# A change to a kernel

A Trainium2 kernel in Tile. Each change is traced through the code before it is run; then its result is given, and at the end why.

## The inputs

From the reference program:

~~~python
D_MODEL = 1024
BATCH = 1
SEQ = 1024
DEPTH = 1
PLE_DIM = 256
D_FF = 2816
EPS = 1e-6
GLA_HEADS = 4
GLA_DK = 128
GLA_DV = 256
GLA_LOWRANK = 16
GLA_TAU = 16.0
GLA_CHUNK = 64
DSA_HEADS = 8
DSA_LATENT = 128
IDX_HEADS = 8
IDX_DIM = 64
TOPK_MAX = 256
Q_BLOCK = 128
REL_BUCKETS = 32
REL_MAX_DIST = 128
IN_SIZES = (
    GLA_HEADS * GLA_DK,
    GLA_HEADS * GLA_DK,
    GLA_HEADS * GLA_DV,
    GLA_HEADS * GLA_DV,
    GLA_LOWRANK,
    DSA_HEADS * DSA_LATENT,
    DSA_LATENT,
    IDX_HEADS * IDX_DIM,
    IDX_DIM,
    IDX_HEADS,
    2 * D_MODEL,
)
D_IN = sum(IN_SIZES)
kernel_name = "gla_dsa_parallel_hybrid_macaron"
_drawn_inputs = setup_inputs
def setup_inputs(seed: int = 0) -> dict:
    key = jax.random.key(seed)
    ks = jax.random.split(key, 24)
    L, D, F = DEPTH, D_MODEL, D_FF
    def dense(k, shape, fan_in):
        return jax.random.normal(k, shape, jnp.float32) * (fan_in ** -0.5)
    def gain(k, shape):
        return 1.0 + 0.05 * jax.random.normal(k, shape, jnp.float32)
    return {
        "x": jax.random.normal(ks[0], (BATCH, SEQ, D), jnp.float32),
        "p": jax.random.normal(ks[1], (DEPTH, BATCH, SEQ, PLE_DIM), jnp.float32),
        "ffn1_norm": gain(ks[2], (L, D)),
        "ffn1_w_in": dense(ks[3], (L, D, 2 * F), D),
        "ffn1_w_out": dense(ks[4], (L, F, D), F),
        "mix_norm": gain(ks[5], (L, D)),
        "mix_w_in": dense(ks[6], (L, D, D_IN), D),
        "gla_alpha_w": dense(ks[7], (L, GLA_LOWRANK, GLA_HEADS * GLA_DK), GLA_LOWRANK),
        "gla_alpha_b": 0.1 * jax.random.normal(ks[8], (L, GLA_HEADS * GLA_DK), jnp.float32),
        "gla_out_norm": gain(ks[9], (L, GLA_HEADS * GLA_DV)),
        "gla_w_out": dense(ks[10], (L, GLA_HEADS * GLA_DV, D), GLA_HEADS * GLA_DV),
        "ckv_norm": gain(ks[11], (L, DSA_LATENT)),
        "dsa_w_out": dense(ks[12], (L, DSA_HEADS * DSA_LATENT, D), DSA_HEADS * DSA_LATENT),
        "rel_bias": 0.5 * jax.random.normal(ks[13], (REL_BUCKETS, DSA_HEADS), jnp.float32),
        "mix_w_out": dense(ks[14], (L, D, D), D),
        "ffn2_norm": gain(ks[15], (L, D)),
        "ffn2_w_in": dense(ks[16], (L, D, 2 * F), D),
        "ffn2_w_out": dense(ks[17], (L, F, D), F),
        "ple_norm": gain(ks[18], (L, D)),
        "ple_w_gate": dense(ks[19], (L, D, D), D),
        "ple_w_proj": dense(ks[20], (L, PLE_DIM, D), PLE_DIM),
        "final_norm": gain(ks[21], (D,)),
    }
def setup_inputs(seed=0):
    import zlib
    import numpy as np
    out = dict(_drawn_inputs(seed))
    spreads = {}
    factors = {'gla_alpha_b': 4.714,
     'gla_out_norm': 11.206,
     'ckv_norm': 8.0,
     'ffn2_norm': 3.299,
     'ple_norm': 55.328}
    for name, (base, spread) in spreads.items():
        noise = np.random.default_rng([zlib.crc32(name.encode()), seed]).standard_normal(out[name].shape)
        drawn = base * np.exp(spread * noise) if base else spread * noise
        out[name] = __import__('jax').numpy.asarray(drawn.astype(out[name].dtype))
    for name, factor in factors.items():
        out[name] = (out[name] * factor).astype(out[name].dtype)
    return out
~~~

## The kernel

This version passes the check below. Parts that the changes do not touch are left out, as marked.

~~~python
import collections
import math
from contextlib import ExitStack
import numpy as np
import concourse.bass as bass
import concourse.tile as tile
from concourse import mybir
F32 = mybir.dt.float32
FR = mybir.dt.float32r
U8 = mybir.dt.uint8
I32 = mybir.dt.int32
AF = mybir.ActivationFunctionType
# ... lines 13 to 17 left out
P = 128
T = 1024
KD = 8
NF = 22
KP = KD // 2
FP = NF // 2
WINDOWS = ((0, 4), (4, 8), (8, 11))
ORDER = (0, 1, 2, 3, 4, 5, 6, 7)
AHEAD = 4
# ... lines 27 to 29 left out
H = 4
# ... lines 31 to 35 left out
SIGNED = 6
# ... lines 37 to 40 left out
BANK = {1: 0, 6: 0, 7: 0, 4: 0, 5: 1, 3: 1, 2: 2}
G1, GM, G2, GP, GF, GO = (8 * i for i in range(6))
GAB, GCK, NG = 48, 52, 53
MISC, IQ, DKV, GQ, GK, GV, DQ, GR, GT = 0, 1, 5, 6, 10, 14, 22, 30, 38
def F(ap):
    return ap.bitcast(F32)
class Layer:
    def __init__(self, tc, a):
        self.tc, self.nc, self.a = tc, tc.nc, a
        self.pe = None
        self.te, self.ve, self.ac, self.pl = (_InOrder(tc, getattr(tc.nc, e)) for e in ("tensor", "vector", "scalar", "gpsimd"))
    def pool(self, name, bufs=1, side=None, space=None):
        kw = {}
        if space is not None:
            kw["space"] = space
        if space is not DRAM:
            kw["reuse_waits"] = "tile"
        if side is not None:
            kw["side"] = side
        cm = self.tc.tile_pool(name=name, bufs=bufs, **kw)
        return cm
    def unit(self, pool, tag, name, dtype=F32, bufs=None, shape=(P, T)):
        kw = {} if bufs is None else {"bufs": bufs}
        return pool.tile(list(shape), dtype, tag=tag, name=name, **kw)
    def banks(self, **tags):
        if self.pe is not None:
            self.pe.close()
        self.pe = ExitStack()
        self.pp = self.pe.enter_context(self.pool("ps" + "".join(tags), space=PSUM))
        self.tags = tags
        self.turn = {"d": 0, "s": 0}
    def psum(self, shape, dtype, tag=None, name=None):
        if tag in self.tags:
            return self.pp.tile(shape, dtype, tag=tag, name=name, bufs=self.tags[tag])
        more = {"d": "e", "s": "t"}[tag]
        own = {"d": 2, "s": 1}[tag]
        n = own + self.tags.get(more, 0)
        i = self.turn[tag]
        self.turn[tag] = (i + 1) % n
        if i < own:
            return self.pg.tile(shape, dtype, tag=tag, name=name, bufs=own)
        return self.pp.tile(shape, dtype, tag=more, name=name, bufs=self.tags[more])
    def raw(self, src, kt, small=None):
        if small is not None:
            raw = small.tile([P, kt * P], F32, tag="m", name="wr")
        else:
            raw = self.wp.tile([P, kt * P], F32, tag="wr", name="wr", bufs=4)
        self.nc.sync.dma_start(raw, src)
        return raw
    def weight(self, src, kt, small=None, ac=None, eng=None, raw=None):
        nc = self.nc
        if raw is None:
            raw = self.raw(src, kt, small)
        if small is not None:
            wh, wl = (small.tile([P, kt * P], FR, tag="m", name=n) for n in ("wh", "wl"))
        else:
            wh, wl = (self.wp.tile([P, kt * P], FR, tag="w", name=n, bufs=5) for n in ("wh", "wl"))
        (ac or nc.scalar).activation(wh, raw, AF.Copy)
        (eng or self.weng).tensor_tensor(wl, raw, F(wh), op=ALU.subtract)
        return wh, wl
    def dense(self, src, kt, xs, w=None, halves=(0, 1), te=None, mid=None, order=None):
        te = te or self.nc.tensor
        wh, wl = w or self.weight(src, kt)
        ps = {h: self.psum([P, 512], F32, tag="d", name="pd") for h in halves}
        for i, k in enumerate(order or range(kt)):
            self.column(te, ps, (wh, wl), k, xs[k], i == 0, i == kt - 1)
            if mid is not None and i == kt - 3:
                next(mid, None)
        return [(slice(h * 512, h * 512 + 512), ps[h]) for h in halves]
    def column(self, te, ps, w, k, x, first, last):
        (wh, wl), (xh, xl) = w, x
        ks = slice(k * P, (k + 1) * P)
        for ww, moving in ((wh, (xh, xl)), (wl, (xh,))):
            for h in ps:
                for v in moving:
                    te.matmul(ps[h], ww[:, ks], v[:, h * 512:h * 512 + 512],
                              start=first and ww is wh and v is xh, stop=last and ww is wl)
    def split(self, src, pool, tag, gain=None, ac=None, eng=None):
        ac, eng = ac or self.nc.scalar, eng or self.nc.vector
        xh = pool.tile([P, T], FR, tag=tag, name="xh")
        xl = pool.tile([P, T], FR, tag=tag, name="xl")
        if gain is None:
            ac.activation(xh, src, AF.Copy)
            eng.tensor_tensor(xl, src, F(xh), op=ALU.subtract)
        else:
            g = self.gains[:, gain:gain + 1]
            ac.activation(xh, src, AF.Copy, scale=g)
            eng.scalar_tensor_tensor(xl, src, g, F(xh), op0=ALU.mult, op1=ALU.subtract)
        return xh, xl
    def rfactor(self, ss, n, out, direct=True, c0=0, c1=8):
        for _ in self.rsteps(ss, n, out, self.nc.tensor, direct, c0, c1):
            pass
    def rsteps(self, ss, n, out, te, direct=True, c0=0, c1=8):
        nc = self.nc
        nb = c1 - c0
        r = self.rp.tile([P, 8], F32, tag="r8", name="r8", bufs=2)[:, :nb]
        for a in range(c0, c1, 4):
            pt = self.psum([P, 4, P], F32, tag="s", name="pstat")
            for c in range(4):
                te.transpose(pt[:, c, :], ss[:, (a + c) * P:(a + c + 1) * P], self.ident)
            nc.vector.tensor_reduce(r[:, a - c0:a - c0 + 4], pt, axis=AX.X, op=ALU.add)
        nc.vector.tensor_scalar(r, r, 1.0 / n, EPS, op0=ALU.mult, op1=ALU.add)
        nc.gpsimd.tensor_tensor(r, r, self.mhalf[:, :nb], op=ALU.pow)
        if direct:
            dg = ss[:, c0 * P:c1 * P]
            nc.vector.tensor_tensor(dg.rearrange("p (c t) -> p c t", c=nb),
                                    self.ident[:, None, :].broadcast_to([P, nb, P]),
                                    r[:, :, None].broadcast_to([P, nb, P]), op=ALU.mult)
            yield
            for a in range(0, nb * P, 512):
                ps = self.psum([P, 512], F32, tag="s", name="pr")
                te.matmul(ps, self.ones, dg[:, a:a + 512], start=True, stop=True)
                nc.scalar.activation(out[:, c0 * P + a:c0 * P + a + 512], ps, AF.Copy)
            return
        pt = self.psum([P, 512], F32, tag="s", name="pr")
        te.transpose(pt[:nb, :P], r, self.ident)
        rt = self.rp.tile([P, P], F32, tag="rt", name="rt", bufs=1)
        nc.vector.tensor_copy(rt[:nb, :], pt[:nb, :P])
        row = self.dr.tile([nb, P], F32, name="d_r")
        nc.sync.dma_start(row, rt[:nb, :])
        w = row[:, :]
        nc.sync.dma_start(out[:, c0 * P:c1 * P], bass.AP(w.tensor, w.offset, [[0, P], [1, nb * P]]))
    def products(self, a, w):
        jobs = [_Job(a[w + "i"][f], KP) for f in range(NF)]
# ... lines 165 to 178 stand in the diff
            self.loaded += 1
            for r, row in enumerate(((2, 1), (1, 1))):
                t = self.wp.tile([P, 1024], F32, tag="wr", name="wr", bufs=4)
                self.nc.sync.dma_start(t[:, :2 * j.n], j.src[r])
# ... lines 183 to 189 stand in the diff
        p, x, y, op = (
            (5, (2, 1), (2, 2), ALU.add), (6, 5, (1, 1), ALU.subtract),
            (3, (1, 2), 6, ALU.subtract), (7, (1, 1), (2, 1), ALU.subtract))[step]
# ... lines 193 to 199 stand in the diff
        self.ve.tensor_tensor(w[:, 1, :n], src, F(w[:, 0, :n]), op=ALU.subtract)
        return w
    def split7(self):
        job, q = self.next
        if job < len(self.jobs):
            j = self.jobs[job]
            self.ready.append(self.headrest(j.w[SEVEN[q]], j.n))
            self.next = (job, q + 1) if q < 6 else (job + 1, 0)
    def seven(self, job):
        j, ps = self.jobs[job], {}
        for q, p in enumerate(SEVEN):
            at = BANK[p]
            new = at not in ps
            if new:
                ps[at] = self.psum([P, 512], F32, tag="d", name="pd")
            w = self.ready.pop(0)
            for i in range(j.n // P):
                x = j.ops[p][i]
                for ww, half in ((0, 0), (0, 1), (1, 0)):
# ... lines 219 to 276 stand in the diff
        def source(p, j):
            t, h = {1: (hid[2 * j], lo), 2: (hid[2 * j + 1], lo), 3: (hid[2 * j + 1], hi), 5: (ts[2 * j], lo),
                    4: (ts[2 * j], hi), 6: (ts[2 * j + 1], lo), 7: (ts[2 * j + 1], hi)}[p]
            return t[:, h]
        def feed(wi):
# ... lines 282 to 293 stand in the diff
        def bring(n):
            for j in (2 * n, 2 * n + 1):
                H[j] = hp.tile([P, T], F32, tag="h", name="hr")
                nc.sync.dma_start(H[j], (keep or self.a["xT"])[j])
        us = {}
        def sums(f):
            b1, b2 = us.pop(f - 1), us.pop(f)
            ta, tb = (hp.tile([P, T], F32, tag="h", name="ts") for _ in range(2))
            self.later(f + 1, 2, lambda: (
                self.ve.tensor_tensor(ta[:, lo], b1[:, hi], b1[:, lo], op=ALU.subtract),
                self.pl.tensor_tensor(tb[:, hi], b2[:, hi], b1[:, hi], op=ALU.subtract)))
            self.later(f + 1, 4, lambda: self.ve.tensor_tensor(tb[:, lo], b2[:, hi], ta[:, lo], op=ALU.subtract))
            self.later(f + 1, 5, lambda: (
                self.pl.tensor_tensor(ta[:, hi], b2[:, lo], tb[:, lo], op=ALU.subtract),
                nc.sync.dma_start(ts[f - 1], ta), nc.sync.dma_start(ts[f], tb)))
        def hidden(f):
            g = pool.tile([P, T], F32, tag="t", name="g")
            u = us[f] = hp.tile([P, T], F32, tag="h", name="u")
            tt = self.ve.tensor_tensor
            def final(A):
                self.ve.scalar_tensor_tensor(u[:, lo], A, 0.5, g[:, lo], op0=ALU.mult, op1=ALU.mult)
                nc.sync.dma_start(hid[f], u)
                if f % 2:
                    sums(f)
            def done(p, ps):
                if p in (1, 5, 6):
                    t, h = {1: (g, lo), 5: (u, hi), 6: (g, hi)}[p]
                    self.ac.activation(t[:, h], ps, AF.Copy)
                elif p == 7:
                    tt(u[:, hi], u[:, hi], ps, op=ALU.add)
                    self.ac.activation(g[:, hi], g[:, hi], AF.Silu)
                    self.pl.tensor_tensor(g[:, hi], g[:, hi], R[:, hi], op=ALU.mult)
                elif p == 4:
                    self.ve.scalar_tensor_tensor(u[:, hi], u[:, hi], 0.5, g[:, hi], op0=ALU.mult, op1=ALU.mult)
                    self.ac.activation(g[:, lo], g[:, lo], AF.Silu)
                    self.pl.tensor_tensor(g[:, lo], g[:, lo], R[:, lo], op=ALU.mult)
                    self.later(f + 1, 1, lambda: final(ps))
                else:
                    h = lo if p == 2 else hi
                    tt(g[:, h], g[:, h], ps, op=ALU.add)
                    tt(g[:, h], g[:, h], R[:, h], op=ALU.mult)
            return done
        def added(n):
            def done(p, ps):
                i, h = {1: (0, lo), 5: (1, hi), 6: (0, hi), 3: (0, hi), 7: (1, hi), 2: (0, lo), 4: (1, lo)}[p]
# ... lines 339 to 408 stand in the diff
                    if q in (4, 6) and raws:
                        self.first.append(self.weight(None, KD, ac=self.ac, eng=self.ve, raw=raws.pop(0)))
# ... lines 411 to 439 stand in the diff
        cp = es.enter_context(self.pool("const"))
        self.rp = cp
        self.pg = es.enter_context(self.pool("psg", space=PSUM))
        self.dr = dr = es.enter_context(self.pool("dr", space=DRAM))
        self.weng = nc.vector
        d = {}
        for nm, n in (("h", 8), ("q", 4), ("k", 4), ("v", 8), ("sgr", 8), ("dq", 8), ("gate", 16),
                      ("og", 16), ("od", 16), ("hid", NF), ("h2", KD)):
            d[nm] = [dr.tile([P, T], F32, name=f"d_{nm}{i}") for i in range(n)]
        d["ts"] = [dr.tile([P, T], F32, name=f"d_ts{i}") for i in range(NF)]
        d["dkv"] = dr.tile([P, T], F32, name="d_dkv")
        d["bias"] = dr.tile([P, AH, 256], F32, name="d_bias")
        d["rel"] = dr.tile([AH, 384], F32, name="d_rel")
        self.banks(e=5)
        ew = ExitStack()
        self.wp = ew.enter_context(self.pool("w1", side="right"))
        ex = ExitStack()
        xp = ex.enter_context(self.pool("x", bufs=16, side="right"))
        ef = ExitStack()
        hp = _Tagged(ef.enter_context(self.pool("h1")), {"h": 8})
        fp = self.wsp = _Tagged(ef.enter_context(self.pool("f1")), {"xb": 12, "t": 3, "m": 7, "ws": 3})
# ... lines 461 to 472 stand in the diff
        nc.vector.memset(self.ones, 1.0)
        self.mhalf = cp.tile([P, 16], F32, name="mhalf")
        nc.vector.memset(self.mhalf, -0.5)
        hs, xs, R, rs = self.ffn(hs, G1, GM, d, None, fp, hp, xp, (a["wm"][MISC], a["wm"][IQ]))
        for j in range(KD):
            nc.sync.dma_start(d["h"][j], hs[j])
        ef.close()
        self.banks(e=2, t=3)
        ek = ExitStack()
        mk = ek.enter_context(self.pool("mk"))
        em = ExitStack()
        mv = em.enter_context(self.pool("mv"))
        self.mixer_in(xs, (R, rs), d, mk, mv)
        self.banks(qk=3, pv=1, t=1)
        ea = ExitStack()
        at = ea.enter_context(self.pool("at"))
        gates = self.project([(GT + i, d["gate"][i], AF.Sigmoid) for i in range(16)], xs, R, mv)
        self.weave(self.latent(d, mk, at), gates, LAT_SHARE)
        ea.close()
        em.close()
        ex.close()
        ek.close()
        self.banks(e=5)
        self.weng = nc.vector
        ex = ExitStack()
        xp = ex.enter_context(self.pool("x2", bufs=16, side="right"))
        ey = ExitStack()
        yp = ey.enter_context(self.pool("y", bufs=16))
        hp = _Tagged(ey.enter_context(self.pool("h2")), {"h": 8})
        em = ExitStack()
        mg = _Tagged(em.enter_context(self.pool("mg")), {"t": 3})
        hs = self.mixer_out(d, mg, xp, yp, hp)
        em.close()
        ex.close()
# ... lines 507 to 513 stand in the diff
                pj = self.unit(fp, "t", "pj")
                nc.sync.dma_start(pj, a["pT"][j])
                pxs.append(self.split(pj, fp, "xb"))
        hs, xs, R, rs = self.ffn(hs, G2, GP, d, d["h2"], fp, hp, yp, (a["wpg"][0], a["wpg"][1]), embedding)
        ss = self.unit(fp, "xb", "ss")
        Rf = self.unit(fp, "xb", "Rf")
        for half in range(2):
            cs = slice(half * 512, half * 512 + 512)
            def gate(n):
                return self.dense(a["wpg"][n], KD, xs, halves=(half,))[0][1]
            def proj(n, te=None):
                return self.dense(None, 2, pxs, w=self.weight(a["wpp"][n], 2, fp), halves=(half,), te=te)[0][1]
            done = []
            if half == 0:
                ws = [self.first.pop(0) for _ in range(2)]
                pgs = [{0: self.psum([P, 512], F32, tag="d", name="pd")} for _ in ws]
                for i, k in enumerate(ORDER[:6]):
                    self.column(self.te, pgs[0], ws[0], k, xs[k], i == 0, False)
                pps = [proj(0, self.te)]
                for i, k in enumerate(ORDER[:6]):
                    self.column(self.te, pgs[1], ws[1], k, xs[k], i == 0, False)
                pps.append(proj(1, self.te))
                for n in range(2):
                    for k in ORDER[6:]:
                        self.column(self.te, pgs[n], ws[n], k, xs[k], False, k == ORDER[-1])
                next(rs)
                pps.append(proj(2, self.te))
                pgs.append({0: self.dense(a["wpg"][2], KD, xs, halves=(0,), te=self.te, mid=rs)[0][1]})
                done = [(pp, pg[0]) for pp, pg in zip(pps, pgs)]
            for n in range(KD):
                pg, pp = done.pop(0)[::-1] if done else (gate(n), proj(n))
                t = self.unit(fp, "t", "t1")
                g, y = t[:, :512], t[:, 512:]
                nc.vector.tensor_tensor(g, pg, R[:, cs], op=ALU.mult)
                nc.scalar.activation(g, g, AF.Sigmoid)
                nc.vector.tensor_tensor(y, pp, g, op=ALU.mult)
                h = hs[n][:, cs]
                nc.vector.tensor_tensor(h, h, y, op=ALU.add)
                if n == 0:
                    nc.scalar.activation(ss[:, cs], h, AF.Square)
                else:
                    nc.scalar.activation(g, h, AF.Square)
                    nc.vector.tensor_tensor(ss[:, cs], ss[:, cs], g, op=ALU.add)
            self.rfactor(ss, T, Rf, c0=4 * half, c1=4 * half + 4)
            for n in range(KD):
                h = hs[n][:, cs]
                nc.vector.scalar_tensor_tensor(h, h, self.gains[:, GF + n:GF + n + 1], Rf[:, cs],
# ... lines 561 to 567 left out
    def weave(self, first, second, share):
        c1 = c2 = 0.0
        while True:
            if c2 * share <= c1 * (1 - share):
                got = next(second, None)
                if got is not None:
# ... lines 574 to 576 left out
            got = next(first, None)
            if got is None:
                break
            c1 += got
        for _ in second:
            pass
    def mixer_in(self, xs, R, d, mk, mv):
        nc, a = self.nc, self.a
        wm = a["wm"]
        R, rs = R
# ... lines 587 to 594 left out
        def proj(i, **kw):
            return self.dense(wm[i], KD, xs, **kw)
        first = [proj(MISC, te=self.te, w=self.first.pop(0), order=ORDER)]
        next(rs)
        first.append(proj(IQ, te=self.te, w=self.first.pop(0), mid=rs))
        self.weng = nc.vector
        self.misc = misc = mi.tile([P, T], F32, name="misc")
        for hs, pm in first[0]:
            nc.vector.tensor_tensor(misc[:, hs], pm, R[:, hs], op=ALU.mult)
        zero = mv.tile([P, T], F32, tag="ev", name="zero", bufs=2)
# ... lines 605 to 608 left out
        klo = mx.tile([P, T], FR, tag="rl", name="klo", bufs=2)
        lo, hi = slice(0, 64), slice(64, 128)
        nc.scalar.activation(kst[lo], misc[lo], AF.Copy)
        nc.scalar.activation(kz0[lo], misc[lo], AF.Copy)
        nc.scalar.activation(kz0[hi], zero[hi], AF.Copy)
        nc.scalar.activation(kz1[lo], zero[lo], AF.Copy)
        nc.vector.tensor_tensor(klo[lo], misc[lo], F(kst[lo]), op=ALU.subtract)
        nc.sync.dma_start(F(kst[hi]), F(klo[lo]))
        nc.sync.dma_start(F(kz1[hi]), F(kz0[lo]))
# ... lines 618 to 620 left out
        def index_query(n):
            q = mv.tile([P, T], F32, tag="ev", name="iq", bufs=2)
            for hs, pq in proj(IQ + n) if n else first[1]:
                nc.vector.tensor_tensor(q[:, hs], pq, R[:, hs], op=ALU.mult)
            qh = [mx.tile([P, T], FR, tag="qh", name="qh", bufs=4) for _ in range(2)]
            ql = mx.tile([P, T], FR, tag="ql", name="ql", bufs=2)
            nc.scalar.activation(qh[0][lo], q[lo], AF.Copy)
            nc.scalar.activation(qh[1][hi], q[hi], AF.Copy)
            nc.vector.tensor_tensor(ql[lo], q[lo], F(qh[0][lo]), op=ALU.subtract)
            nc.vector.tensor_tensor(ql[hi], q[hi], F(qh[1][hi]), op=ALU.subtract)
            nc.sync.dma_start(F(qh[0][hi]), F(qh[0][lo]))
            nc.sync.dma_start(F(qh[1][lo]), F(qh[1][hi]))
            return qh, ql
        def index_score(n, qh, ql):
            for b in range(2, 8):
                nk = (b + 1) * P
                bs = slice(b * P, (b + 1) * P)
                for i in range(2):
# ... lines 639 to 642 left out
                    pss = [self.psum([P, 512], F32, tag="s", name="psc") for _ in cols]
                    for (c0, c1), ps in zip(cols, pss):
                        nc.tensor.matmul(ps[:, :c1 - c0], qh[i][:, bs], kst[:, c0:c1], start=True, stop=False)
                    for (c0, c1), ps in zip(cols, pss):
                        nc.tensor.matmul(ps[:, :c1 - c0], ql[:, bs], (kz0, kz1)[i][:, c0:c1], start=False, stop=True)
                    r = mx.tile([P, T], F32, tag="rl", name="relu", bufs=2)
                    for (c0, c1), ps in zip(cols, pss):
                        nc.scalar.activation(r[:, c0:c1], ps[:, :c1 - c0], AF.Relu)
# ... lines 651 to 653 left out
                    else:
                        nc.vector.scalar_tensor_tensor(sc[b], r[:, :nk], w, sc[b], op0=ALU.mult, op1=ALU.add)
        iq = [index_query(0)]
        for g in range(2):
            pt = self.psum([P, 4, P], F32, tag="s", name="ptr")
# ... lines 659 to 663 left out
        for n in range(1, 4):
            iq.append(index_query(n))
            index_score(n - 1, *iq[n - 1])
        dkv = mv.tile([P, T], F32, tag="ev", name="dkv", bufs=2)
        for hs, pk in proj(DKV):
            nc.vector.tensor_tensor(dkv[:, hs], pk, R[:, hs], op=ALU.mult)
# ... lines 670 to 674 left out
        for h in range(H):
# ... lines 676 to 682 left out
        for t, _ in enumerate(self.project(todo, xs, R, mv)):
            while spent < TOPK_PACE * (t + 1):
                got = next(rounds, None)
                if got is None:
# ... lines 687 to 691 left out
        for _ in rounds:
            pass
        eg.close()
    def topk(self, sc, cm, mv):
# ... lines 696 to 711 left out
        ve = _InOrder(self.tc, nc.vector)
        def count(bit, signed):
            blocks = by_sign if signed else range(2, SIGNED)
# ... lines 715 to 746 left out
        lo, up = small("lo", I32), small("up", I32)
        nc.vector.tensor_scalar(lo, key, 0xffff, None, op0=ALU.bitwise_and)
        nc.vector.tensor_scalar(up, key, 16, None, op0=ALU.logical_shift_right)
        nc.vector.tensor_scalar(lo, lo, 1, None, op0=ALU.add)
        nc.vector.tensor_scalar(cand, lo, 16, None, op0=ALU.logical_shift_right)
        nc.vector.tensor_tensor(up, up, cand, op=ALU.add)
        nc.vector.tensor_scalar(lo, lo, 0xffff, None, op0=ALU.bitwise_and)
        nc.vector.tensor_scalar(up, up, 16, None, op0=ALU.logical_shift_left)
        nc.vector.tensor_tensor(cand, lo, up, op=ALU.bitwise_or)
# ... lines 756 to 796 left out
    def gla(self, d, gp):
# ... lines 798 to 805 left out
        BUFS = {"e": 3, "X": 2, "o": 2}
# ... lines 807 to 811 left out
        for h in range(H):
# ... lines 813 to 895 left out
            sq = [u("ss"), u("e")]
            os = []
# ... lines 898 to 930 left out
    def latent(self, d, mk, at):
        nc, a = self.nc, self.a
        BUFS = {"l": 5, "pt": 4, "q": 4, "ct": 2}
        def u(tag, shape=(P, T), dtype=F32):
            return at.tile(list(shape), dtype, tag=tag, name=f"a_{tag}", bufs=BUFS.get(tag, 1))
# ... lines 936 to 961 left out
        ss = u("l")
# ... lines 963 to 978 left out
        for pair in range(AH // 2):
# ... lines 980 to 986 left out
            for b in range(8):
# ... lines 988 to 991 left out
                for i in range(2):
# ... lines 993 to 1008 left out
                    parts = []
# ... lines 1010 to 1031 left out
                for s0 in range(0, b + 1, 4):
                    s1 = min(s0 + 4, b + 1)
                    ph = u("pt", shape=(P, 4, 256), dtype=FR)
                    pl = u("pt", shape=(P, 4, 256), dtype=FR)
                    for s in range(s0, s1, 2):
# ... lines 1037 to 1041 left out
                        src = pt[:, :e].rearrange("p a b c -> p a (b c)")
                        xs = slice(s - s0, s - s0 + e)
# ... lines 1044 to 1059 left out
    def reload(self, src, pool):
        nc = self.nc
        xs = []
# ... lines 1063 to 1069 left out
    def mixer_out(self, d, mg, xp, yp, hp):
        nc, a = self.nc, self.a
        xs, ys, hs = [], [], []
# ... lines 1073 to 1096 left out
class _InOrder:
    def __init__(self, tc, eng):
        self.tc, self.eng, self.last = tc, eng, None
    def __getattr__(self, name):
        def call(*args, **kw):
            ins = getattr(self.eng, name)(*args, **kw)
            if self.last is not None:
                self.tc.add_manual_dep(ins.ins, self.last, NOSYNC, reason="program order")
# ... lines 1105 to 1109 left out
        self.src, self.n, self.blk = src, kps * P, {}
# ... lines 1111 to 1113 left out
    def tile(self, shape, dtype, tag=None, name=None, bufs=None):
        return self.p.tile(shape, dtype, tag=tag, name=name, bufs=bufs or self.b.get(tag, 1))
# ... lines 1116 to 1151 left out
        for wi, (k0, k1) in enumerate(WINDOWS):
# ... lines 1153 to 1165 left out
    for nm, src in (("wgo", "gla_w_out"), ("wdo", "dsa_w_out"), ("wmo", "mix_w_out"), ("wpg", "ple_w_gate"),
                    ("wpp", "ple_w_proj")):
# ... lines 1168 to 1187 left out
~~~

## The check

Each version is built for the chip and then run in the instruction-level simulator with its race detector on. The run must end, and the outputs must be finite and agree with the reference within bounds. A version can fail by a data race, a semaphore race, a deadlock, NaN or inf, wrong values, a read of memory that it has not written, or a refusal by the build. The simulator fills memory that was never written with NaN and refuses most reads of bytes that still belong to an earlier tile. Tile gives a tile its slot at its first write; tiles of one tag take their slots in the order in which the code first writes them, while other ready work may be reordered; a deadlock over slots is found when the kernel is built. The race detector takes semaphore waits and drains, with what follows from them, as order. Queue order serves between TensorE's matmuls and transposes, except in the row-tile case below; on another engine it does not order a compute instruction's write after an earlier compute instruction's read, whatever the distance. It also counts as data races, when nothing orders them, two engines on one PSUM bank and 32-partition quadrant, reads included; two matmuls from different row tiles of one tiling mode into one bank and quadrant; and two Pool instructions in which different Q7 cores both read or both write the same 16 partitions, the cores being counted from each operand's start partition. A wait on an engine's compute instruction covers its earlier compute instructions. Most reads of SBUF or PSUM bytes last written under another tensor's name are refused, padding included.

## Change 1, to the kernel above

~~~diff
--- before.py
+++ after.py
@@ -165,14 +165,17 @@
         for wi, (k0, k1) in enumerate(WINDOWS):
             jobs += [_Job(a[f"{w}o{wi}"][n], k1 - k0) for n in range(KP)]
         return jobs
-    def start(self, jobs):
-        self.jobs = jobs
+    def start(self, jobs, plain):
+        self.jobs, self.plain = jobs, plain
         self.loaded, self.ready, self.todo = 0, [], collections.defaultdict(list)
-        self.next = (1, 0)
+        self.next = (plain, 0)
         self.load7()
-        self.load7()
-        j = jobs[0]
-        j.w = {k: self.headrest(j.blk[k], j.n) for k in ((1, 1), (1, 2), (2, 1), (2, 2))}
+        self.blocks(0, (1, 2))
+    def blocks(self, f, rows):
+        j = self.jobs[f]
+        for r in rows:
+            for c in (1, 2):
+                j.w[r, c] = self.headrest(j.blk[r, c], j.n)
     def load7(self):
         if self.loaded < len(self.jobs):
             j = self.jobs[self.loaded]
@@ -183,7 +186,7 @@
                 for c in range(2):
                     j.blk[row[0], c + 1] = t[:, c * j.n:(c + 1) * j.n]
             j.w = {1: j.blk[1, 1], 2: j.blk[1, 2], 4: j.blk[2, 2], 7: j.blk[2, 1]}
-    def sums7(self, job, step):
+    def sums7(self, job, step, eng=None):
         if job >= len(self.jobs):
             return
         j = self.jobs[job]
@@ -193,7 +196,7 @@
         x, y = (j.blk[v] if isinstance(v, tuple) else j.w[v] for v in (x, y))
         if p != 7:
             j.w[p] = self.wsp.tile([P, 512], F32, tag="ws", name="ws")[:, :j.n]
-        self.pl.tensor_tensor(j.w[p], x, y, op=op)
+        (eng or self.pl).tensor_tensor(j.w[p], x, y, op=op)
     def headrest(self, src, n):
         w = self.wp.tile([P, 2, 512], FR, tag="w", name="w", bufs=5)
         self.ac.activation(w[:, 0, :n], src, AF.Copy)
@@ -219,58 +222,99 @@
                     self.te.matmul(ps[at], w[:, ww, i * P:(i + 1) * P], x[:, half * 512:half * 512 + 512],
                                    start=new and i == 0 and ww == 0 and half == 0,
                                    stop=(i + 1) * P == j.n and ww == 1, skip_group_check=True)
+            j.done(p, ps[at])
             self.split7()
             if q < 4:
-                self.sums7(job + 1, q)
+                self.sums7(job + 1, q, self.ve if job in self.crowded else None)
             if q == 3:
                 self.load7()
-            j.done(p, ps[at])
             for f in self.todo.pop((job, q), []):
                 f()
             yield q
     def later(self, job, q, f):
         self.todo[job + q // 7, q % 7].append(f)
-    def part(self, src, pool, tag, ac=None, eng=None):
+    def head(self, src, pool, tag, gain=None):
         o = pool.tile([P, T], FR, tag=tag, name="xo")
-        (ac or self.ac).activation(o[:, :512], src, AF.Copy)
-        (eng or self.ve).tensor_tensor(o[:, 512:], src, F(o[:, :512]), op=ALU.subtract)
+        if gain is None:
+            self.ac.activation(o[:, :512], src, AF.Copy)
+        else:
+            self.ac.activation(o[:, :512], src, AF.Copy, scale=gain)
+        return o
+    def rest(self, o, src, gain=None):
+        if gain is None:
+            self.ve.tensor_tensor(o[:, 512:], src, F(o[:, :512]), op=ALU.subtract)
+        else:
+            self.ve.scalar_tensor_tensor(o[:, 512:], src, gain, F(o[:, :512]), op0=ALU.mult, op1=ALU.subtract)
+    def part(self, src, pool, tag):
+        o = self.head(src, pool, tag)
+        self.rest(o, src)
         return o
     def ffn(self, hs, gain, gain2, d, keep, pool, hp, xa, follow, beside=None):
         nc = self.nc
+        plain = self.plain
         lo, hi = slice(0, 512), slice(512, 1024)
-        vx, ax, px = nc.vector, nc.scalar, nc.gpsimd
+        self.crowded = (NF - 1, NF)
         def place(p):
             return (xa, "x") if p < 5 else (pool, "xb")
         def m(name="m"):
             return pool.tile([P, 512], F32, tag="m", name=name)
         xs = {p: [None] * KP for p in SEVEN}
-        plain, late = {}, []
-        square, R, rs = self.squares(pool, False)
-        def ready(kp):
-            y1, y2 = hs[2 * kp], hs[2 * kp + 1]
-            t1, t2, t3 = m(), m(), m()
-            vx.tensor_tensor(t1, y1[:, hi], y1[:, lo], op=ALU.subtract)
-            px.tensor_tensor(t3, y2[:, hi], y1[:, hi], op=ALU.subtract)
-            vx.tensor_tensor(t2, y2[:, hi], t1, op=ALU.subtract)
-            px.tensor_tensor(y2[:, lo], y2[:, lo], t2, op=ALU.subtract)
-            for p, t in ((5, t1), (6, t2), (7, t3)):
-                xs[p][kp] = self.part(t, *place(p), ax, vx)
-            def four():
-                xs[4][kp] = self.part(y2[:, lo], *place(4))
-            self.later(1, kp, four)
-        for kp in range(KP):
-            for j in (2 * kp, 2 * kp + 1):
+        alone = {}
+        square, R, rs = self.squares(pool)
+        gains = [self.gains[:, gain + j:gain + j + 1] for j in range(KD)]
+        def tile_alone(j):
+            if keep is not None:
+                nc.sync.dma_start(keep[j], hs[j])
+            two = ((1, lo), (0, hi)) if j % 2 == 0 else ((2, lo), (3, hi))
+            os = [self.head(hs[j][:, h], *place(p), gains[j]) for p, h in two]
+            for (p, h), o in zip(two, os):
+                self.rest(o, hs[j][:, h], gains[j])
+                alone[j, h.start] = o
+                if p:
+                    xs[p][j // 2] = o
+        def with_sums(p, kps=range(KP)):
+            at = {}
+            for kp in kps:
+                y1, y2 = hs[2 * kp], hs[2 * kp + 1]
+                g1, g2 = gains[2 * kp:2 * kp + 2]
+                if p == 5:
+                    o, x = y1[:, lo], None
+                    self.ve.tensor_tensor(o, y1[:, hi], y1[:, lo], op=ALU.subtract)
+                    self.ac.activation(o, o, AF.Copy, scale=g1)
+                elif p == 6:
+                    o, x, y = y1[:, lo], y2[:, hi], y1[:, lo]
+                elif p == 7:
+                    o, x, y = y1[:, hi], y2[:, hi], y1[:, hi]
+                    self.ac.activation(o, o, AF.Copy, scale=g1)
+                else:
+                    o, x, y = y2[:, lo], y2[:, lo], y1[:, lo]
+                if x is not None:
+                    self.ve.scalar_tensor_tensor(o, x, g2, y, op0=ALU.mult, op1=ALU.subtract)
+                at[kp] = o
+                xs[p][kp] = self.head(o, *place(p))
+            for kp in kps:
+                self.rest(xs[p][kp], at[kp])
+        for j in range(KD):
+            tile_alone(j)
+            if plain == 1:
                 square(j, hs[j])
-                if keep is not None:
-                    nc.sync.dma_start(keep[j], hs[j])
-                vx.tensor_scalar(hs[j], hs[j], self.gains[:, gain + j:gain + j + 1], None, op0=ALU.mult)
-                for p, h in (((1, lo), (0, hi)), ((2, lo), (3, hi)))[j % 2]:
-                    o = plain[j, h.start] = self.part(hs[j][:, h], *place(p), ax, vx)
-                    if p:
-                        xs[p][kp] = o
-            if kp:
-                ready(kp - 1)
-        ready(KP - 1)
+        if plain > 1:
+            for j in range(KD):
+                square(j, hs[j])
+            self.blocks(1, (1,))
+            self.load7()
+        else:
+            self.load7()
+            self.sums7(plain, 0, self.ve)
+            self.split7()
+        with_sums(5)
+        if plain > 1:
+            self.blocks(1, (2,))
+            self.load7()
+        else:
+            self.sums7(plain, 1, self.ve)
+            self.sums7(plain, 2, self.ve)
+            self.split7()
         ops = [{p: [None] * (k1 - k0) for p in SEVEN} for k0, k1 in WINDOWS]
         H = [None] * KD
         hid, ts = d["hid"], d["ts"]
@@ -282,12 +326,16 @@
             k0, k1 = WINDOWS[wi]
             todo = [(p, i) for p in SEVEN for i in range(k1 - k0)]
             n, asked = len(todo), []
-            for c in range(n):
+            def ask():
                 while todo and len(asked) < 6:
                     p, i = todo.pop(0)
                     t = m("b")
                     nc.sync.dma_start(t, source(p, k0 + i))
                     asked.append((t, p, i))
+            ask()
+            yield 0
+            for c in range(n):
+                ask()
                 t, p, i = asked.pop(0)
                 ops[wi][p][i] = self.part(t, *place(p))
                 yield c + 1
@@ -339,70 +387,106 @@
                 t = H[2 * n + i][:, h]
                 self.ve.tensor_tensor(t, t, ps, op=ALU.add)
             return done
-        for f in range(1, NF):
+        for f in range(plain, NF):
             self.jobs[f].ops = xs
         for wi in range(len(WINDOWS)):
             for n in range(KP):
                 j = self.jobs[NF + wi * KP + n]
                 j.ops, j.done = ops[wi], added(n)
-        w = self.jobs[0].w
-        pp = {(a, h): self.psum([P, 512], F32, tag="d", name="pd") for a in range(2) for h in (0, 512)}
-        for step in range(4):
-            self.sums7(1, step)
-        self.load7()
-        self.split7()
-        for kp in range(KP):
+        pps = []
+        def matmuls(f, kp, i, a, h, first, last):
+            w, x, ps = self.jobs[f].w[a + 1, i + 1], alone[2 * kp + i, h], pps[f][a, h]
             ks = slice(kp * P, (kp + 1) * P)
-            for i in range(2):
-                for a in range(2):
-                    for ww, halves in ((0, (0, 512)), (1, (0,))):
-                        for h in (0, 512):
-                            for v in halves:
-                                self.te.matmul(pp[a, h], w[a + 1, i + 1][:, ww, ks], plain[2 * kp + i, h][:, v:v + 512],
-                                               start=(kp == 0 and i == 0 and ww == 0 and v == 0),
-                                               stop=(kp == KP - 1 and i == 1 and ww == 1))
-        for _ in range(AHEAD - 1):
-            self.split7()
-        next(rs)
-        self.later(1, 0, lambda: next(rs, None))
-        def first():
+            for ww, v in ((0, 0), (0, 512), (1, 0)):
+                self.te.matmul(ps, w[:, ww, ks], x[:, v:v + 512], start=first and ww == 0 and v == 0,
+                               stop=last and ww == 1)
+        def evacuate(f):
             g = pool.tile([P, T], F32, tag="t", name="g")
-            u = us[0] = hp.tile([P, T], F32, tag="h", name="u")
+            u = us[f] = hp.tile([P, T], F32, tag="h", name="u")
             for a, t in enumerate((g, u)):
                 for h in (lo, hi):
-                    self.ve.tensor_tensor(t[:, h], pp[a, h.start], R[:, h], op=ALU.mult)
+                    self.ve.tensor_tensor(t[:, h], pps[f][a, h.start], R[:, h], op=ALU.mult)
             self.ac.activation(g, g, AF.Silu)
             self.ve.scalar_tensor_tensor(u, u, 0.5, g, op0=ALU.mult, op1=ALU.mult)
-            nc.sync.dma_start(hid[0], u)
-        self.later(1, 1, first)
+            nc.sync.dma_start(hid[f], u)
+            if f % 2:
+                sums(f)
+        pps.append({(a, h): self.psum([P, 512], F32, tag="d", name="pd") for a in range(2) for h in (0, 512)})
+        for kp in range(KP):
+            if kp == KP - 1 and plain == 1:
+                next(rs)
+            for a, i in ((a, i) for a in range(2) for i in range(2)) if kp == KP - 1 else \
+                    ((a, i) for i in range(2) for a in range(2)):
+                for h in (0, 512):
+                    matmuls(0, kp, i, a, h, kp == 0 and i == 0, kp == KP - 1 and i == 1)
+        if plain == 1:
+            next(rs, None)
+            with_sums(6)
+            self.sums7(plain, 3, self.ve)
+            self.split7()
+            with_sums(7)
+            self.split7()
+            self.later(plain, 1, lambda: evacuate(0))
+        else:
+            pps.append({})
+            for a, h in ((0, 0), (0, 512), (1, 0), (1, 512)):
+                if (a, h) == (1, 0):
+                    next(rs, None)
+                elif (a, h) == (0, 512):
+                    next(rs)
+                    with_sums(6)
+                elif (a, h) == (1, 512):
+                    evacuate(0)
+                pps[1][a, h] = self.psum([P, 512], F32, tag="d", name="pd")
+                for kp in range(KP):
+                    for i in range(2):
+                        matmuls(1, kp, i, a, h, kp == 0 and i == 0, kp == KP - 1 and i == 1)
+            self.sums7(plain, 0, self.ve)
+            self.split7()
+            self.sums7(plain, 1, self.ve)
+            self.sums7(plain, 2, self.ve)
+            self.split7()
+            self.split7()
+            with_sums(7)
+            self.sums7(plain, 3, self.ve)
+            self.split7()
+            self.later(plain, 1, lambda: evacuate(1))
+        for kp in range(KP):
+            self.later(plain, 1 + kp, lambda kp=kp: with_sums(4, (kp,)))
         feeds, made, turn = None, 0, 0
         follow, raws, xn = list(follow), [], None
-        for job in range(1, len(self.jobs)):
+        for job in range(plain, len(self.jobs)):
             if job < NF:
                 self.jobs[job].done = hidden(job)
             out = job - NF
             last = job == len(self.jobs) - 1
             if out + 1 in (0, KP, 2 * KP):
                 wi = (out + 1) // KP
-                feeds, made, turn = feed(wi), 0, 0
+                made, turn = 0, 0
                 total, freed = 7 * (WINDOWS[wi][1] - WINDOWS[wi][0]), self.jobs[job].n // P
             if out == 2 * KP:
-                square, Rn, rsn = self.squares(pool, True)
+                square, Rn, rsn = self.squares(pool)
                 xn = [None] * KD
             def take(*js):
                 for j in js:
                     xn[j] = self.split(H[j], xa, "x", gain2 + j, self.ac, self.ve)
             for q in self.seven(job):
-                if feeds is not None:
+                if feeds is not None and out + 1 not in (-1, KP - 1, 2 * KP - 1):
                     turn += 1
-                    while made < min(total, -(-total * turn // 12), freed * turn):
+                    while made < min(total, -(-total * turn // 13), freed * turn):
                         made = next(feeds)
                     if made == total:
                         feeds = None
-                if job == NF - 1 and q in (3, 6):
-                    bring(q // 3 - 1)
-                if job == NF and q > 4:
-                    bring(q - 3)
+                if out + 2 in (0, KP, 2 * KP) and q == 5:
+                    feeds = feed((out + 2) // KP)
+                    next(feeds)
+                if -1 <= out < KP - 1 and q == 4:
+                    bring(out + 1)
+                if out > 2 * KP and q in (2, 4):
+                    j = 2 * (out - 2 * KP - 1) + (q == 4)
+                    square(j, H[j])
+                    if j < 2:
+                        take(j)
                 if last:
                     if q < len(follow):
                         raws.append(self.raw(follow[q], KD))
@@ -411,29 +495,20 @@
                     take(*{0: (2,), 3: (3, 4), 5: (5,), 6: (6, 7)}.get(q, ()))
                     if q == 2 and beside is not None:
                         beside()
-            if out >= 2 * KP:
-                n = out - 2 * KP
-                for j in (2 * n, 2 * n + 1):
-                    square(j, H[j])
-                if n == 0:
-                    take(0, 1)
+        for j in (KD - 2, KD - 1):
+            square(j, H[j])
         return H, xn, Rn, rsn
-    def squares(self, tpool, ordered):
-        nc = self.nc
-        ve, ac, pl = (self.ve, self.ac, self.pl) if ordered else (nc.vector, nc.scalar, nc.gpsimd)
-        parts = [self.unit(self.rp, "ss", "ss", bufs=1), self.unit(tpool, "t", "ss")]
+    def squares(self, tpool):
+        ss = self.unit(self.rp, "ss", "ss", bufs=1)
         R = self.unit(self.rp, "R", "R", bufs=1)
         def square(j, h):
-            ss = parts[j % 2]
-            if j < 2:
-                ac.activation(ss, h, AF.Square)
+            if j == 0:
+                self.ac.activation(ss, h, AF.Square)
             else:
                 sq = self.unit(tpool, "t", "sq")
-                ac.activation(sq, h, AF.Square)
-                (ve if j > 5 else pl).tensor_tensor(ss, ss, sq, op=ALU.add)
-            if j == KD - 1:
-                ve.tensor_tensor(parts[0], parts[0], parts[1], op=ALU.add)
-        return square, R, self.rsteps(parts[0], T, R, self.te)
+                self.ac.activation(sq, h, AF.Square)
+                self.ve.tensor_tensor(ss, ss, sq, op=ALU.add)
+        return square, R, self.rsteps(ss, T, R, self.te)
     def run(self):
         tc, nc, a = self.tc, self.nc, self.a
         es = ExitStack()
@@ -461,12 +536,13 @@
         self.gains = cp.tile([P, NG], F32, name="gains")
         nc.sync.dma_start(self.gains, a["gains"])
         self.first = []
-        self.start(self.products(a, "w1"))
+        self.start(self.products(a, "w1"), 2)
         hs = []
         for j in range(KD):
             hj = self.unit(hp, "h", f"h{j}")
             nc.sync.dma_start(hj, a["xT"][j])
             hs.append(hj)
+        self.load7()
         self.ident = cp.tile([P, P], F32, name="ident")
         nc.sync.dma_start(self.ident, a["consts"][:, 0:128])
         self.ones = cp.tile([P, P], F32, name="ones")
@@ -507,7 +583,8 @@
         ef = ExitStack()
         fp = self.wsp = _Tagged(ef.enter_context(self.pool("f2")), {"xb": 12, "t": 3, "m": 7, "ws": 3})
         self.weng = nc.vector
-        self.start(self.products(a, "w2"))
+        self.start(self.products(a, "w2"), 1)
+        self.load7()
         pxs = []
         def embedding():
             for j in range(2):
~~~

### Trace

1. The hunks, in order.
- `start(jobs, plain)`: `next = (plain, 0)`, one `load7` instead of two. `blocks(f, rows)` splits weight blocks into tag "w" (5 slots).
- `sums7` takes an engine (Pool or VectorE).
- `seven`: `j.done` now precedes `split7`.
- `head`/`rest` split `part` in two, with a gain. `ffn` drops the scaling of `hs` and the "m" tiles. `with_sums` writes sums into halves of `hs` (tag "h", 8 slots). `squares` uses one accumulator.
- `feed` prefetches and yields 0 first.
- The first `plain` products are plain: `pps[0]`, `pps[1]` (PSUM tag "d"), with `evacuate(f)` writing `g` (tag "t") and `u` (tag "h").
- Later loops: new places for `bring`, `feed`, `square`, `take`.
- `run`: `plain` is 2 for ffn1 and 1 for ffn2, with a `load7` after each start.

2. Raw weights, tag "wr", 4 slots, 2 per job. In ffn1 `start` loads job 0 and `run` loads job 1: all 4 in use. The third `load7` (job 2) follows `blocks(0, (1, 2))`, which reads both rows of job 0. The fourth (job 3) follows `blocks(1, (1,))` and `blocks(1, (2,))`. Job 4 is loaded at job 2, q = 3, when 4 + 4 = 8 `split7` calls have passed and all 7 operands of job 2 are split. The slots suffice.

3. Split weights, "w", 5 slots. Tiles 1 to 4 are job 0, 5 to 8 job 1, 9 to 12 the first four of job 2. Tile 6 (`blocks(1, (1,))`, second) reuses tile 1, whose last matmul is in job 0. Those matmuls need only the `alone` tiles, which `tile_alone` makes earlier on the same engines. Tile 12 reuses tile 7, read last at (a, h) = (1, 512) of job 1, issued before it. No cycle arises from "w" itself.

4. Are the sums right after the gain has moved? p = 5: y1lo becomes g1(y1hi - y1lo) = t1. p = 6: y1lo becomes g2*y2hi - t1 = t2. p = 7: y1hi is scaled by g1, then becomes g2*y2hi - g1*y1hi. p = 4: y2lo becomes g2*y2lo - t2. These match the old t1, t2, t3 and four, given the old `hs` scaled in place. Order matters (7 after 6, 4 after 6), and it is kept. `square` and the `keep` DMA are traced before the overwrites, so the tile tracker holds the writes back.

5. Tag "x", 16 slots: `alone` takes p = 0, 1, 2, 3, four each, 16 in all. The p = 4 tiles take over from the p = 0 ones, read last by job 0 or job 1 matmuls, which precede `later(plain, 1 + kp, ...)`. "xb": 5, 6, 7 give 12 of 12. Both fit.

6. PSUM "d": 2 own plus `e=5` make 7 slots. `pps[0]` takes 4 and `pps[1]` takes three more, which is 7. The eighth, at (1, 512), turns round to the slot of `pps[0][0, 0]`. The call `evacuate(0)` stands just before it and reads that tile into `g`. So the turn needs `evacuate(0)` to get under way.

7. Where does `evacuate(0)` put its result? `u = us[f] = hp.tile([P, T], F32, tag="h", name="u")`. The pool is `hp = _Tagged(..., {"h": 8})`, a line the diff leaves alone, and `_Tagged.tile` uses `bufs or self.b.get(tag, 1)`, so 8 slots. In `run`, eight tiles `hj = self.unit(hp, "h", ...)` are loaded by DMA. All 8 slots are occupied, so `u`, the ninth tile of the tag, cannot be first written until some `hs[j]` has had its last access.

8. Which `hs` tile is done by then? After `evacuate(0)` the code traces `with_sums(7)`, which for every kp reads and writes `y1[:, hi]` and reads `y2[:, hi]`: that is all eight tiles, in `self.ac.activation(o, o, AF.Copy, scale=g1)` and `self.ve.scalar_tensor_tensor(o, x, g2, y, ...)`. After that, `self.later(plain, 1 + kp, lambda kp=kp: with_sums(4, (kp,)))` reads `y1[:, lo]` and rewrites `y2[:, lo]`. For kp = 0 it runs at (2, 1), touching `hs[0]` and `hs[1]`. None of the eight is free at `evacuate(0)`.

9. Can the scheduler reorder around it? The first write of `u` is `self.ve.tensor_tensor(t[:, h], pps[f][a, h.start], R[:, h], op=ALU.mult)` with a = 1. The sums of `with_sums(7)` and `with_sums(4, ...)` are also `self.ve`. `_InOrder` adds `self.tc.add_manual_dep(ins.ins, self.last, NOSYNC, reason="program order")`, so each VectorE instruction of that wrapper follows the one before it. The lines setting `self.last` are left out, but the reason text and the printed edge give them their purpose. Thus the write of `u` must precede `with_sums(7)` on VectorE, while its slot needs the end of `with_sums(4, (0,))`, later on VectorE: a cycle.

10. Did the old code escape it? There sums 5, 6 and 7 went to "m" tiles, so `hs[0]` was last read in `ready(0)`, before any `u`. The remaining `four` for kp = 0 touched only `y2 = hs[1]`, at (1, 0), one step before `first` at (1, 1). The new in-place sums with `y1[:, lo]` read by p = 4 lengthen the life of `hs[0]` past that point. This is a real difference, not a shared habit.

11. ffn2, plain = 1: `self.later(plain, 1, lambda: evacuate(0))` is appended before `with_sums(4, (0,))` under the same key (1, 1), and the list runs in order. There too `u` is written first, and `hs[0]` is read after it. `mixer_out` is partly left out, but its pool also has `{"h": 8}` and `hs[0..7]` are all used, so the same cycle appears a second time.

12. Remaining places. `crowded = (21, 22)` merely sends the sums of the next job to VectorE. `rsteps` gets its two `next` calls in both branches: the first builds the diagonal, the second writes `R`, before `evacuate(0)`. `feed` yields 0 and `made` starts at 0, consistent with `made = next(feeds)`. "t" has 3 slots, and the `sq` tiles are short-lived. `ws` takes p = 5, 6, 3, three of three. Operand types are as before, and no Pool instruction gains a PSUM operand.

13. Weighing: arithmetic, weight slots and PSUM turns hold. The slot cycle on tag "h" in ffn1 lies on every schedule, since it rests on an exact count (8 slots, 8 live tiles) and the forced VectorE order. It should be found while the kernel is built, before anything runs. The forecast is a deadlock over slots.

Verdict before the run: it deadlocks (chance of passing: 6 in 100).

### Result

The version deadlocked.

~~~text
DeadlockException: Deadlock detected!
Tile wr_760 (needed by I-761, InstDMACopy from kernel.py::185) is waiting for a slot of tag 'wr' (without tag= or offset=, a tile's tag is its name) of pool 'w1' (bufs=4); all of that tag's slots are held by wr_343, wr_345, wr_373, wr_375.
Tile u_591 (needed by I-594, InstTensorTensor from kernel.py::1179) is waiting for a slot of tag 'h' of pool 'h1' (bufs=8); all of that tag's slots are held by h0_239, h1_241, h2_243, h3_245, h4_247, h5_249, h6_251, h7_253.
If the tiles on a line above must be live at the same time, raise bufs= for their tag or give some of them another tag.
  line 1260, in kernel: with tile.TileContext(nc, schedule_with_timeline_sim=True) as tc:
~~~

## Trying a fix

Steps 7 to 9 found it: u_591 is the u of evacuate(0), and h0_239 to h7_253 hold all 8 slots; wr_760 waits downstream. Four must end before evacuate(0): forming p = 4's sum early and moving with_sums(7) up frees every y1, also curing evacuate(1) and step 11.

~~~diff
--- before.py
+++ after.py
@@ -288,9 +288,11 @@
                     self.ac.activation(o, o, AF.Copy, scale=g1)
                 else:
-                    o, x, y = y2[:, lo], y2[:, lo], y1[:, lo]
+                    o, x = y2[:, lo], None
                 if x is not None:
                     self.ve.scalar_tensor_tensor(o, x, g2, y, op0=ALU.mult, op1=ALU.subtract)
                 at[kp] = o
                 xs[p][kp] = self.head(o, *place(p))
+                if p == 6:
+                    self.ve.scalar_tensor_tensor(y2[:, lo], y2[:, lo], g2, y1[:, lo], op0=ALU.mult, op1=ALU.subtract)
             for kp in kps:
                 self.rest(xs[p][kp], at[kp])
@@ -437,4 +439,5 @@
                     with_sums(6)
                 elif (a, h) == (1, 512):
+                    with_sums(7)
                     evacuate(0)
                 pps[1][a, h] = self.psum([P, 512], F32, tag="d", name="pd")
@@ -448,5 +451,4 @@
             self.split7()
             self.split7()
-            with_sums(7)
             self.sums7(plain, 3, self.ve)
             self.split7()
~~~

Four y1 slots are free before evacuate(0). They serve u of products 0, 1 and 2 and then ta; with_sums(4, (0,)) frees the slot for tb. The early sum reads the finished t2 in y1[:, lo], and p = 7 needs only fresh "xb" slots, 12 in all, so no new wait on a matmul arises. Space is unchanged. The left-out SEVEN order and a fault in the later loops that the deadlock hid remain the risks. Chance of passing: 75 in 100.

The patched version passed the check.

The pass confirms that the cycle on tag "h" is gone and that wr_760's wait went with it; the patched version was not run on a chip. "Four must end before evacuate(0)" is too strong: that write needs one free slot, and the others serve later tiles. The patch cures the fault. It gives up the place of with_sums(7) after the (1, 512) matmuls, which now wait behind it. Neither move was tested alone.

## Why change 1 failed

A tile takes its slot at its first write, by the check's own statement, so the last use that frees a slot may not be ordered after that write. Before the change, sums 5, 6 and 7 went to "m" tiles and sum 4 into the low half of the odd tile of each pair, so `hs[0]` was finished before any `u`.

On a chip. The build stops while the instructions are being ordered, so no program exists and nothing reaches a chip.

The trace in hindsight. The forecast was right, and steps 7 to 9 decided it. Step 4 is wrong where it says that sum 7 must come after sum 6. Sum 6 writes `y1[:, lo]`, while sum 7 reads and writes only high halves. What sum 7 must follow is sum 5, which reads the unscaled `y1[:, hi]`; the code and the patched version keep that order, so the forecast is not affected. Step 1 is too broad where it says that `ffn` drops the "m" tiles: only the sums leave that tag, and `feed` still takes its tiles by `t = m("b")`.

Step 9 rested on the left-out lines that set `self.last`; the message fits that reading without proving it. Step 11's second cycle, in ffn2, was not reported by the failing build, whose message names, for tag "h", only pool `h1`. The patched version does not have it: there `with_sums(7)` already stood before `evacuate(0)`, and with sum 4 formed early it is the last use of each `y1`. Step 2's count for "wr" holds.

To carry over. When a change lengthens the life of a tile, for instance by making sums in place, count the live tiles of its tag at each new tile's first write. If they hold every slot, check that at least one of them has no use ordered after that write, whether by an in-order engine wrapper or through a chain of other dependencies.
